# Reordering the query-block pairs inside each head's attention pipeline, with the matching schedule, buffer indexing and waits

A Trainium2 kernel in raw Bass, reviewed for correctness before it was run.

## The reference

~~~python
import jax, jax.numpy as jnp
from jax import lax
import numpy as np
D_MODEL = 1024
BATCH = 1
SEQ = 1024
DEPTH = 1
CHUNK = 64
Q_BLOCK = 128
HEAD_DIM = 64
N_SB_HEADS = 8
N_FOX_HEADS = 8
SB_WIDTH = N_SB_HEADS * HEAD_DIM
FOX_WIDTH = N_FOX_HEADS * HEAD_DIM
N_BRANCHES = 2
D_FF = 2816
CONV_WIDTH = 3
EPS = 1e-6
OFF_SB = 0
OFF_FOX = OFF_SB + 3 * SB_WIDTH
OFF_FORGET = OFF_FOX + 3 * FOX_WIDTH
OFF_GATE = OFF_FORGET + N_FOX_HEADS
IN_COLS = OFF_GATE + N_BRANCHES * D_MODEL
kernel_name = "hybrid_stickbreak_fox_convffn"
def rms_norm(x, g):
    xf = x.astype(jnp.float32)
    y = xf * lax.rsqrt(jnp.mean(xf * xf, axis=-1, keepdims=True) + EPS)
    return y.astype(x.dtype) * g
def split_heads(t, n_heads):
    b, s, _ = t.shape
    return t.reshape(b, s, n_heads, HEAD_DIM).transpose(0, 2, 1, 3)
def merge_heads(t):
    b, h, s, d = t.shape
    return t.transpose(0, 2, 1, 3).reshape(b, s, h * d)
def stick_breaking_attention(q, k, v):
    seq = q.shape[2]
    scale = HEAD_DIM ** -0.5
    outs = []
    for start in range(0, seq, Q_BLOCK):
        end = start + Q_BLOCK
        qb = q[:, :, start:end]
        kp, vp = k[:, :, :end], v[:, :, :end]
        z = jnp.einsum("bhqd,bhkd->bhqk", qb, kp).astype(jnp.float32) * scale
        q_pos = start + jnp.arange(Q_BLOCK)[:, None]
        k_pos = jnp.arange(end)[None, :]
        strict = k_pos < q_pos
        log_fail = jnp.where(strict, jax.nn.log_sigmoid(-z), 0.0)
        after = lax.cumsum(log_fail, axis=3, reverse=True) - log_fail
        w = jnp.where(strict, jnp.exp(jax.nn.log_sigmoid(z) + after), 0.0)
        outs.append(jnp.einsum("bhqk,bhkd->bhqd", w.astype(v.dtype), vp))
    return jnp.concatenate(outs, axis=2)
def forgetting_attention(q, k, v, log_f):
    seq = q.shape[2]
    scale = HEAD_DIM ** -0.5
    c = lax.cumsum(log_f, axis=2)
    outs = []
    for start in range(0, seq, Q_BLOCK):
        end = start + Q_BLOCK
        qb = q[:, :, start:end]
        kp, vp = k[:, :, :end], v[:, :, :end]
        z = jnp.einsum("bhqd,bhkd->bhqk", qb, kp).astype(jnp.float32) * scale
        z = z + c[:, :, start:end, None] - c[:, :, None, :end]
        q_pos = start + jnp.arange(Q_BLOCK)[:, None]
        k_pos = jnp.arange(end)[None, :]
        z = jnp.where(k_pos <= q_pos, z, -jnp.inf)
        p = jax.nn.softmax(z, axis=-1)
        outs.append(jnp.einsum("bhqk,bhkd->bhqd", p.astype(v.dtype), vp))
    return jnp.concatenate(outs, axis=2)
def causal_depthwise_conv(u, w, b):
    c = u.shape[-1]
    y = lax.conv_general_dilated(
        u, w.astype(u.dtype)[:, None, :],
        window_strides=(1,), padding=[(CONV_WIDTH - 1, 0)],
        dimension_numbers=("NWC", "WIO", "NWC"), feature_group_count=c)
    return y + b
def setup_inputs(seed: int = 0) -> dict:
    key = jax.random.key(seed)
    ks = jax.random.split(key, 16)
    nrm = lambda k, shape, fan_in: jax.random.normal(k, shape, jnp.float32) * fan_in ** -0.5
    gain = lambda k, shape: 1.0 + 0.1 * jax.random.normal(k, shape, jnp.float32)
    return {
        "x": jax.random.normal(ks[0], (BATCH, SEQ, D_MODEL), jnp.float32),
        "g_mix": gain(ks[1], (DEPTH, D_MODEL)),
        "w_in": nrm(ks[2], (DEPTH, D_MODEL, IN_COLS), D_MODEL),
        "b_forget": jax.random.uniform(ks[3], (DEPTH, N_FOX_HEADS), jnp.float32, 1.0, 5.0),
        "b_gate": 0.01 * jax.random.normal(ks[4], (DEPTH, N_BRANCHES * D_MODEL), jnp.float32),
        "g_q": gain(ks[5], (DEPTH, HEAD_DIM)),
        "g_k": gain(ks[6], (DEPTH, HEAD_DIM)),
        "w_o_sb": nrm(ks[7], (DEPTH, SB_WIDTH, D_MODEL), SB_WIDTH),
        "w_o_fox": nrm(ks[8], (DEPTH, FOX_WIDTH, D_MODEL), FOX_WIDTH),
        "w_out": nrm(ks[9], (DEPTH, D_MODEL, D_MODEL), D_MODEL),
        "g_ffn": gain(ks[10], (DEPTH, D_MODEL)),
        "w_up": nrm(ks[11], (DEPTH, D_MODEL, 2 * D_FF), D_MODEL),
        "conv_w": nrm(ks[12], (DEPTH, CONV_WIDTH, 2 * D_FF), CONV_WIDTH),
        "conv_b": 0.01 * jax.random.normal(ks[13], (DEPTH, 2 * D_FF), jnp.float32),
        "w_down": nrm(ks[14], (DEPTH, D_FF, D_MODEL), D_FF),
    }
def reference(x, g_mix, w_in, b_forget, b_gate, g_q, g_k, w_o_sb, w_o_fox, w_out,
              g_ffn, w_up, conv_w, conv_b, w_down):
    b, s, _ = x.shape
    for layer in range(DEPTH):
        h = rms_norm(x, g_mix[layer])
        proj = h @ w_in[layer]
        q_sb = split_heads(proj[..., OFF_SB:OFF_SB + SB_WIDTH], N_SB_HEADS)
        k_sb = split_heads(proj[..., OFF_SB + SB_WIDTH:OFF_SB + 2 * SB_WIDTH], N_SB_HEADS)
        v_sb = split_heads(proj[..., OFF_SB + 2 * SB_WIDTH:OFF_FOX], N_SB_HEADS)
        q_fx = split_heads(proj[..., OFF_FOX:OFF_FOX + FOX_WIDTH], N_FOX_HEADS)
        k_fx = split_heads(proj[..., OFF_FOX + FOX_WIDTH:OFF_FOX + 2 * FOX_WIDTH], N_FOX_HEADS)
        v_fx = split_heads(proj[..., OFF_FOX + 2 * FOX_WIDTH:OFF_FORGET], N_FOX_HEADS)
        q_fx = rms_norm(q_fx, g_q[layer])
        k_fx = rms_norm(k_fx, g_k[layer])
        f_logit = (proj[..., OFF_FORGET:OFF_GATE] + b_forget[layer]).astype(jnp.float32)
        log_f = jax.nn.log_sigmoid(f_logit).transpose(0, 2, 1)
        gates = jax.nn.sigmoid(proj[..., OFF_GATE:] + b_gate[layer]).reshape(b, s, N_BRANCHES, D_MODEL)
        y_sb = merge_heads(stick_breaking_attention(q_sb, k_sb, v_sb)) @ w_o_sb[layer]
        y_fx = merge_heads(forgetting_attention(q_fx, k_fx, v_fx, log_f)) @ w_o_fox[layer]
        mixed = gates[:, :, 0] * y_sb + gates[:, :, 1] * y_fx
        x = x + mixed @ w_out[layer]
        h = rms_norm(x, g_ffn[layer])
        u = causal_depthwise_conv(h @ w_up[layer], conv_w[layer], conv_b[layer])
        gate, val = u[..., :D_FF], u[..., D_FF:]
        x = x + (jax.nn.silu(gate) * val) @ w_down[layer]
    return x
_drawn_inputs = setup_inputs
def setup_inputs(seed=0):
    import zlib
    import numpy as np
    out = dict(_drawn_inputs(seed))
    spreads = {}
    factors = {'b_gate': 25.936, 'g_q': 3.476, 'g_k': 3.37, 'conv_b': 8.0}
    for name, (base, spread) in spreads.items():
        noise = np.random.default_rng([zlib.crc32(name.encode()), seed]).standard_normal(out[name].shape)
        drawn = base * np.exp(spread * noise) if base else spread * noise
        out[name] = __import__('jax').numpy.asarray(drawn.astype(out[name].dtype))
    for name, factor in factors.items():
        out[name] = (out[name] * factor).astype(out[name].dtype)
    return out
~~~

## The kernel before

This version passed the check below.

Parts that the change does not touch are left out, as marked.

~~~python
from contextlib import ExitStack
import concourse.bass as bass
from concourse import mybir
F32 = mybir.dt.float32
F32R = mybir.dt.float32r
ALU = mybir.AluOpType
ACT = mybir.ActivationFunctionType
P = 128
S = 1024
D = 1024
H = 8
HD = 64
FF = 2816
EPS = 1e-6
NEG = -1e30
KT = D // P
TB = S // P
HALF = 512
FT = FF // P
PAIRS = H // 2
OFF_FOX = 3 * H * HD
OFF_FORGET = 2 * OFF_FOX
OFF_GATE = OFF_FORGET + H
SB, FX = 0, 1
def after(eng, sem, value):
    if isinstance(value, int) and value <= 0:
        return
    eng.wait_ge(sem, value)
BLOCKS = 4 * TB
SLOTS = BLOCKS + 4
CHUNK_MMS = 3 * KT
CHUNKS = [dict(target=(FX, SB)[k // 6], c=k % 6, start=3 * k, slots=3 if k < 11 else 2) for k in range(12)]
def block_of(n):
    return n // TB, n % TB, (n // TB) % 2, n // (2 * TB)
def chunk_at(n):
    for k in CHUNKS:
        if 0 <= n - k["start"] < k["slots"]:
            per = CHUNK_MMS // k["slots"]
            return k["target"], k["c"], per * (n - k["start"]), per * (n - k["start"] + 1)
    return None
def copied_at(n):
    for k in CHUNKS:
        if n == k["start"] + k["slots"]:
            return k["target"], k["c"]
    return None
def make_schedule(last):
    groups, aux, e, g = [[] for _ in range(SLOTS)], [None] * SLOTS, 0, 0
    for n in range(SLOTS):
        k = n - n % 2
        if k >= 4:
            q = (k - 4) // 2
            p = q % (TB // 2)
            mine = range(p + 1)
            split = (p + 2) // 2
            for j in (mine[:split] if n % 2 == 0 else mine[split:]):
                groups[n].append(dict(e=e, g=g, q=q, p=p, j=j, unit=(2 * q) // TB))
                e, g = e + 1, g + 1
        done = copied_at(n)
        if done and (done[1] >= 4 or done[0] == FX) and not (last and done[0] == SB):
            aux[n] = dict(e=e, c=done[1], target=done[0])
            e += 1
    return groups, aux, e, g
SCHEDULES = {last: make_schedule(last) for last in (False, True)}
EVENTS, NGROUPS = SCHEDULES[False][2:]
assert EVENTS % 2 == 0 and NGROUPS % 2 == 0
PRO_EVENTS = 2
def v_event(aux, target, c):
    return next(a["e"] for a in aux if a and a["target"] == target and a["c"] == c)
def last_event_of_pair(groups, q):
    return max(g["e"] for gs in groups for g in gs if g["q"] == q)
def last_group_of_pair(groups, q):
    return max(g["g"] for gs in groups for g in gs if g["q"] == q)
def build(nc, x, g_mix, w_in, b_forget, b_gate, g_q, g_k, w_o_sb, w_o_fox, w_out, g_ffn, w_up,
          conv_w, conv_b, w_down, out):
    o_dram = nc.dram_tensor("attn_out_t", (2 * PAIRS * P, S), F32, kind="Internal").ap()
    cum_dram = nc.dram_tensor("neg_cum_forget", (H, S), F32, kind="Internal").ap()
    x2_dram = nc.dram_tensor("mid_residual", (S, D), F32, kind="Internal").ap()
    win_v = w_in[0].rearrange("(k p) n -> p k n", p=P)
    wup_v = w_up[0].rearrange("(k p) n -> p k n", p=P)
    wosb_v = w_o_sb[0].rearrange("(k p) n -> p k n", p=P)
    wofx_v = w_o_fox[0].rearrange("(k p) n -> p k n", p=P)
    with ExitStack() as whole:
        def maker(ctx):
            def sb(name, shape, dt=F32):
                return ctx.enter_context(nc.sbuf_tensor(name, shape, dt))
            def ps(name, shape=(P, S)):
                return ctx.enter_context(nc.psum_tensor(name, list(shape), F32))
            def sem(name):
                return ctx.enter_context(nc.semaphore(name))
            return sb, ps, sem
        sb, _, _ = maker(whole)
        ident = sb("ident", [P, P])
        head_ones = sb("head_ones", [P, P])
        mask_f = sb("mask_f", [P, 2, P])
        maskr = sb("maskr", [P, 2, P], F32R)
        identr = sb("identr", [P, P], F32R)
# ... lines 97 to 105 left out
        with ExitStack() as ctx:
# ... lines 107 to 187 left out
            def _(dve):
                dve.memset(eps_t[:], EPS).then_inc(eps_set, 1)
                dve.wait_ge(gain_in, 16)
                def norm(t, j):
# ... lines 192 to 195 left out
                    dve.scalar_tensor_tensor(out=xn[j][:], in0=xt[j][:], scalar=stat[:, 2, j:j + 1], in1=gain[:],
                                             op0=ALU.mult, op1=ALU.mult).then_inc(xn_done, 1)
                def low(t, j):
                    dve.wait_ge(hi_done, t + 1)
# ... lines 200 to 212 left out
                dve.wait_ge(small_in, 80)
                dve.tensor_scalar(gqk[:, 2:3], gqk[:, 0:1], HD ** -0.5, None, ALU.mult).then_inc(gq_done, 1)
            @block.tensor
            def _(pe):
# ... lines 217 to 234 left out
        with ExitStack() as ctx:
# ... lines 236 to 242 left out
            v = [sb(f"v{b}", [P, TB, 2, P], F32R) for b in range(2)]
            prob = [sb(f"prob{b}", [P, P * (b + 1)]) for b in range(TB)]
            pth = [sb(f"pth{j}", [P, HALF], F32R) for j in range(2)]
            ptl = [sb(f"ptl{j}", [P, HALF], F32R) for j in range(2)]
# ... lines 247 to 253 left out
            den = sb("den", [P, BLOCKS])
            rden = sb("rden", [P, BLOCKS])
            scores = [ps(f"scores{j}") for j in range(2)]
            turn_ps = [ps(f"turn{j}", (P, HALF)) for j in range(2)]
# ... lines 258 to 266 left out
            absd, expd, lned, summed, scanned = (sem(n) for n in ("absd", "expd", "lned", "summed", "scanned"))
            sb_w, fx_exp, inv_den, fx_w = (sem(n) for n in ("sb_w", "fx_exp", "inv_den", "fx_w"))
            pv_done, half_out, o_done = sem("pv_done"), sem("half_out"), sem("o_done")
            o_stored = sem("o_stored")
# ... lines 271 to 275 left out
            def ordinal(i, target, c):
                return 8 + 12 * i + c + (6 if target == SB else 0)
            def qk_ordinal(i, target, c):
                return 4 + 8 * i + c + (4 if target == SB else 0)
            @block.sync
            def _(sp):
                def load(w, slot, col):
                    after(sp, w_low, w - 1)
                    sp.dma_start(raw[slot][:], win_v[:, :, bass.ds(col, P)]).then_inc(raw_in[slot], 16)
                def double_k(br, f):
                    sp.wait_ge(qk_low, f + 1)
                    sp.wait_ge(qk_high, f + 1)
                    for t in (kh, kl):
                        sp.dma_start(t[br][0][HD:P, :].bitcast(F32), t[br][0][0:HD, :].bitcast(F32)).then_inc(k_doubled[br], 16)
                        sp.dma_start(t[br][1][0:HD, :].bitcast(F32), t[br][1][HD:P, :].bitcast(F32)).then_inc(k_doubled[br], 16)
                def store(i, br):
                    sp.wait_ge(o_done, 16 * i + 8 * (br + 1))
                    sp.dma_start(o_dram[bass.ds((i + PAIRS * br) * P, P), :], ost[:]).then_inc(o_stored, 16)
                load(0, 0, OFF_FORGET)
                load(1, 1, 0)
# ... lines 296 to 299 left out
                sp.wait_ge(fgd, 4)
                sp.dma_start(cum_dram[:, :], prob[7][0:H, :]).then_inc(cum_stored, 16)
                double_k(SB, 3)
                sp.wait_ge(cum_stored, 16)
                def iteration(i, last):
                    w = 4 + 6 * i
                    load(w + 2, 0, OFF_FOX + 2 * H * HD + i * P)
                    after(sp, fx_w, 16 * i)
                    for h in range(2):
                        sp.dma_start(cumf[h][:], cum_dram[bass.ds(2 * i + h, 1), :].to_broadcast([P, S])).then_inc(cum_in, 16)
# ... lines 310 to 342 left out
            def _(pe):
# ... lines 344 to 349 left out
                        kt, kind = n // 3, n % 3
                        stat_ = wl if kind == 2 else wh
                        mov = hTl if kind == 1 else hTh
                        mm = pe.matmul(proj[:], stat_[slot][:, kt, :], mov[:, kt, t], start=(n == 0), stop=(n == CHUNK_MMS - 1))
                    if hi == CHUNK_MMS:
                        mm.then_inc(proj_done, 1)
                def turn_free(e, i):
                    after(pe, turned_h, PRO_EVENTS + EVENTS * i + max(e - 1, 0))
                    after(pe, turned_l, PRO_EVENTS + EVENTS * i + max(e - 1, 0))
                def turn_v(k, e):
                    pe.wait_ge(staged, k + 1)
                    for j in range(4):
                        mm = pe.transpose(turn_ps[e % 2][:, j * P:(j + 1) * P], stage[:, j * P:(j + 1) * P], ident[:])
                    mm.then_inc(turned, 1)
                for w in range(4):
                    for c in range(2):
                        k = 2 * w + c
                        multiply(k, w % 2, w, c, 0, CHUNK_MMS)
                        if w == 3:
                            turn_v(k, c)
                def iteration(i, last):
                    groups, aux = SCHEDULES[last][:2]
                    pending = None
                    def weigh(g):
                        slot, h, br = g["g"] % 2, g["unit"] % 2, g["unit"] // 2
                        pe.wait_ge(turned_h, PRO_EVENTS + EVENTS * i + g["e"] + 1)
                        pe.wait_ge(turned_l, PRO_EVENTS + EVENTS * i + g["e"] + 1)
                        if g["j"] == 0:
                            after(pe, o_done, 16 * i + g["q"])
                        diag = g["j"] == g["p"]
                        for kb in range(2):
                            for pt in (pth, ptl):
                                first = g["j"] == 0 and kb == 0 and pt is pth
                                final = diag and kb == 1 and pt is ptl
                                if diag and kb == 1:
                                    mm = pe.matmul(pv[:, P:2 * P], v[br][:, 2 * g["j"] + kb, h, :],
                                                   pt[slot][:, 2 * P:3 * P], start=False, stop=final)
                                else:
                                    mm = pe.matmul(pv[:, 0:2 * P], v[br][:, 2 * g["j"] + kb, h, :],
                                                   pt[slot][:, 2 * P * kb:2 * P * kb + 2 * P], start=first, stop=False)
                        mm.then_inc(pv_done, 1)
                    def score(n):
                        if n < BLOCKS:
                            unit, b, h, br = block_of(n)
                            if b == 0 and h == 0:
                                if br == SB:
                                    pe.wait_ge(qk_low, 8 * i + 4)
                                    pe.wait_ge(qk_high, 8 * i + 4)
                                else:
                                    pe.wait_ge(qk_low, qk_ordinal(i, FX, 3) + 1)
                                    pe.wait_ge(qk_high, qk_ordinal(i, FX, 3) + 1)
                                pe.wait_ge(k_doubled[br], 64 * i + 64)
                            after(pe, score_used, BLOCKS * i + max(n - 1, 0))
                            width = P * (b + 1)
                            for c0 in range(0, width, HALF):
                                c1 = min(c0 + HALF, width)
                                o = scores[n % 2]
                                q_t = qs[br][h][:, b * P:(b + 1) * P]
                                pe.matmul(o[:, c0:c1], q_t, kh[br][h][:, c0:c1], start=True, stop=False)
                                mm = pe.matmul(o[:, c0:c1], q_t, kl[br][h][:, c0:c1], start=False, stop=(c1 < width))
                            mm = pe.matmul(o[:, width - P:width], identr[:], maskr[:, br, :], start=False, stop=True)
                            mm.then_inc(scored, 1)
                    def project(chunk, part, parts):
                        if chunk:
                            target, c, lo, hi = chunk
                            tile = (0 if target == FX else 3) + c // 2
                            cut = [lo + (hi - lo) * p // parts for p in (part, part + 1)]
                            multiply(ordinal(i, target, c), tile % 2, 4 + 6 * i + tile, c, *cut)
                    for n in range(SLOTS):
                        chunk = chunk_at(n)
                        if last and chunk and chunk[0] == SB:
                            chunk = None
                        for g in groups[n]:
                            blk = 2 * g["q"] + 1
                            if blk < 2 * TB:
                                pe.wait_ge(sb_w, 16 * i + blk + 1)
                            else:
                                pe.wait_ge(fx_w, 16 * i + blk - 15)
                            turn_free(g["e"], i)
                            o, col = turn_ps[g["e"] % 2], 0
                            for kb in (2 * g["j"], 2 * g["j"] + 1):
                                for b in (2 * g["p"], 2 * g["p"] + 1):
                                    if kb <= b:
                                        mm = pe.transpose(o[:, col:col + P], prob[b][:, kb * P:(kb + 1) * P], ident[:])
                                        col += P
                            mm.then_inc(turned, 1)
                            if pending is not None:
                                weigh(pending)
                            pending = g
# ... lines 439 to 457 left out
            def _(act):
# ... lines 459 to 478 left out
                for c in range(2):
                    t = slice(HALF * c, HALF * c + HALF)
                    act.wait_ge(proj_done, c + 1)
                    act.activation(prob[6][0:H, 0:HALF] if c == 0 else prob[5][0:H, 0:HALF], proj[0:H, :], ACT.Identity, bias=bfc[:, 0:1]).then_inc(staged, 1)
                act.wait_ge(staged, 2)
                for c in range(2):
                    xg = prob[6][0:H, 0:HALF] if c == 0 else prob[5][0:H, 0:HALF]
                    act.activation(prob[7][0:H, HALF * c:HALF * c + HALF], xg, ACT.Abs).then_inc(fg, 1)
                act.wait_ge(fg, 2)
                act.activation(prob[7][0:H, :], prob[7][0:H, :], ACT.Exp, scale=-1.0).then_inc(fg, 1)
                act.wait_ge(fg, 3)
                act.activation(prob[7][0:H, :], prob[7][0:H, :], ACT.Ln, bias=1.0).then_inc(fg, 1)
                for c in range(6):
                    k = 2 + c
# ... lines 493 to 499 left out
                def iteration(i, last):
# ... lines 501 to 507 left out
                    for n in range(SLOTS + 1):
                        gs = groups[n] if n < SLOTS else []
                        copied = copied_at(n)
                        if copied and not (last and copied[0] == SB):
                            target, c = copied
                            k = ordinal(i, target, c)
                            e_before = 0
                            if c == 5:
                                e_before = e0 + v_event(aux, target, 4) + 1
                            elif c == 0:
                                if target == FX:
                                    e_before = e0
                                else:
                                    e_before = e0 + v_event(aux, FX, 5) + 1
                            stage_copy(k, c, HD ** -0.5 if (target == SB and c < 2) else 1.0,
                                       qk_ordinal(i, target, min(c, 4)), e_before)
                        if n >= 6 and n % 2 == 0:
                            q = (n - 6) // 2
                            h = (2 * q // TB) % 2
                            act.wait_ge(pv_done, NGROUPS * i + last_group_of_pair(groups, q) + 1)
                            after(act, o_done, 16 * i + max(q - 1, 0))
                            src, dst = (slice(HD, P), slice(0, HD)) if h == 0 else (slice(0, HD), slice(HD, P))
                            act.activation(otmp[q % 2][dst, :], pv[src, 0:2 * P], ACT.Copy).then_inc(half_out, 1)
                        if copied and copied[0] == FX and copied[1] < 4:
                            act.wait_ge(staged, ordinal(i, *copied) + 1)
                            act.activation(sqt[:], stage[:], ACT.Square).then_inc(squared, 1)
                        fin = copied_at(n - 1) if n else None
                        if fin and last and fin[0] == SB:
                            fin = None
                        fin_e = aux[n - 1]["e"] if fin and aux[n - 1] else None
                        if fin and fin[0] == FX and fin[1] < 4:
                            act.wait_ge(turned, e0 + fin_e + 1)
                            act.activation(sqt[:], turn_ps[fin_e % 2][:], ACT.Ln, scale=1.0 / HD, bias=eps_t[:, 0:1]).then_inc(turned_h, 1)
                            act.wait_ge(turned_h, e0 + fin_e + 1)
                            act.activation(sqt[:], sqt[:], ACT.Exp, scale=-0.5).then_inc(inv_rms, 1)
                        if fin and fin[1] >= 4:
                            act.wait_ge(turned, e0 + fin_e + 1)
                            after(act, pv_done, NGROUPS * i + (0 if fin[0] == FX else NGROUPS // 2))
                            v_high(fin[0], fin[1], fin_e)
                        if n < BLOCKS:
                            unit, b, h, br = block_of(n)
                        if gs:
                            group_high(gs[0])
                        if n < 2 * TB:
                            pr, s = prob[b], scores[n % 2]
                            act.wait_ge(scored, BLOCKS * i + n + 1)
                            after(act, turned, e0 + (last_event_of_pair(groups, n // 2 - 4) + 1 if n >= TB else 0))
                            if n == 5:
                                act.wait_ge(cum_stored, 16)
                            act.activation(pr[:], s[:, 0:P * (b + 1)], ACT.Abs).then_inc(absd, 1)
                            act.wait_ge(absd, 16 * i + n + 1)
                            act.activation(pr[:], pr[:], ACT.Exp, scale=-1.0).then_inc(expd, 1)
                            for g in gs[1:]:
                                group_high(g)
                            act.wait_ge(expd, 16 * i + n + 1)
                            act.activation(pr[:], pr[:], ACT.Ln, bias=1.0).then_inc(lned, 1)
                        else:
                            for g in gs[1:]:
                                group_high(g)
                        if 1 <= n <= 2 * TB:
                            pb = prob[(n - 1) % TB]
                            act.wait_ge(score_used, BLOCKS * i + n)
                            act.activation(pb[:], pb[:], ACT.Exp).then_inc(sb_w, 1)
                        if 2 * TB <= n < BLOCKS:
                            act.wait_ge(score_used, BLOCKS * i + n + 1)
                            act.activation(prob[b][:], prob[b][:], ACT.Exp, scale=-1.0, bias=row_max[:, n:n + 1],
                                           accum_out=den[:, n:n + 1]).then_inc(fx_exp, 1)
                        if fin:
                            target, c = fin
                            if c < 4:
                                if c == 0:
                                    after(act, scored, BLOCKS * i + (0 if target == FX else 16))
                                if target == FX:
                                    act.wait_ge(turned_l, e0 + fin_e + 1)
                                else:
                                    act.wait_ge(staged, ordinal(i, target, c) + 1)
                                split_high(target, c, qk_ordinal(i, target, c))
                with act.Fori(0, PAIRS - 1) as i:
                    iteration(i, False)
                iteration(PAIRS - 1, True)
            @block.vector
            def _(dve):
                dve.memset(eps_t[:], EPS).then_inc(eps_set, 1)
                def split_low(target, c):
                    t = slice(HALF * (c % 2), HALF * (c % 2) + HALF)
                    hi = qs[target] if c < 2 else kh[target]
                    lo = qs[target] if c < 2 else kl[target]
                    a, b = slice(0, HD), slice(HD, P)
                    dve.tensor_tensor(lo[0][b if c < 2 else a, t], stage[a, :], hi[0][a, t].bitcast(F32), ALU.subtract)
                    dve.tensor_tensor(lo[1][a if c < 2 else b, t], stage[b, :], hi[1][b, t].bitcast(F32), ALU.subtract).then_inc(qk_low, 1)
                def v_low(target, c, e):
                    t = slice(4 * (c % 2), 4 * (c % 2) + 4)
                    for h in range(2):
                        d = dve.tensor_tensor(v[target][:, t, h, HD:P],
                                              turn_ps[e % 2][:].rearrange("p (t h c) -> p t h c", h=2, c=HD)[:, :, h, :],
                                              v[target][:, t, h, 0:HD].bitcast(F32), ALU.subtract)
                    d.then_inc(turned_l, 1)
                for c in range(2):
                    xg = prob[6][0:H, 0:HALF] if c == 0 else prob[5][0:H, 0:HALF]
                    dve.wait_ge(fg, 2)
                    dve.tensor_scalar(xg, xg, 0.0, None, ALU.min).then_inc(fgd, 1)
                dve.wait_ge(fg, 4)
                dve.wait_ge(fgd, 2)
                dve.tensor_tensor_scan(prob[7][0:H, 0:HALF], prob[7][0:H, 0:HALF], prob[6][0:H, 0:HALF], 0.0, ALU.add, ALU.subtract).then_inc(fgd, 1)
                dve.wait_ge(fgd, 3)
                dve.tensor_tensor_scan(prob[7][0:H, HALF:S], prob[7][0:H, HALF:S], prob[5][0:H, 0:HALF], prob[7][0:H, HALF - 1:HALF], ALU.add, ALU.subtract).then_inc(fgd, 1)
                for c in range(6):
                    if c < 4:
                        dve.wait_ge(qk_high, c + 1)
                        split_low(SB, c)
                    else:
                        dve.wait_ge(turned_h, c - 4 + 1)
                        v_low(SB, c, c - 4)
                def iteration(i, last):
                    groups, aux = SCHEDULES[last][:2]
                    e0 = PRO_EVENTS + EVENTS * i
                    def group_low(g):
                        w = (4 if g["j"] < g["p"] else 3) * P
                        dve.wait_ge(turned_h, e0 + g["e"] + 1)
                        dve.tensor_tensor(ptl[g["g"] % 2][:, 0:w], turn_ps[g["e"] % 2][:, 0:w],
                                          pth[g["g"] % 2][:, 0:w].bitcast(F32), ALU.subtract).then_inc(turned_l, 1)
                    for n in range(SLOTS + 1):
                        gs = groups[n] if n < SLOTS else []
                        if n >= 6 and n % 2 == 0:
                            q = (n - 6) // 2
                            h, br, p = (2 * q // TB) % 2, q // 8, q % (TB // 2)
                            r = slice(0, HD) if h == 0 else slice(HD, P)
                            dve.wait_ge(half_out, 16 * i + q + 1)
                            if q % 8 == 0:
                                after(dve, o_stored, 32 * i + 16 * br)
                            dve.tensor_tensor(ost[r, 2 * P * p:2 * P * (p + 1)], pv[r, 0:2 * P], otmp[q % 2][r, :], ALU.add).then_inc(o_done, 1)
                        if n < BLOCKS:
                            unit, b, h, br = block_of(n)
                        if 2 * TB < n <= BLOCKS:
                            m = n - 1
                            f = m - 2 * TB
                            dve.wait_ge(fx_exp, 16 * i + f + 1)
                            dve.reciprocal(rden[:, m:m + 1], den[:, m:m + 1]).then_inc(inv_den, 1)
                            dve.wait_ge(inv_den, 16 * i + f + 1)
                            dve.tensor_scalar(prob[m % TB][:], prob[m % TB][:], rden[:, m:m + 1], None, ALU.mult).then_inc(fx_w, 1)
                        fin = copied_at(n - 1) if n else None
                        if fin and last and fin[0] == SB:
                            fin = None
                        fin_e = aux[n - 1]["e"] if fin and aux[n - 1] else None
                        def finish_aux():
                            if not fin:
                                return
                            target, c = fin
                            if c >= 4:
                                dve.wait_ge(turned_h, e0 + fin_e + 1)
                                v_low(target, c, fin_e)
                            elif target == FX:
                                dve.wait_ge(inv_rms, 4 * i + c + 1)
                                dve.scalar_tensor_tensor(out=stage[:], in0=stage[:], scalar=gqk[:, 2:3] if c < 2 else gqk[:, 1:2],
                                                         in1=sqt[:], op0=ALU.mult, op1=ALU.mult).then_inc(turned_l, 1)
                        finish_aux()
                        if gs:
                            group_low(gs[0])
                        if n < 2 * TB:
                            pr, s, w = prob[b], scores[n % 2], P * (b + 1)
                            dve.wait_ge(lned, 16 * i + n + 1)
                            dve.scalar_tensor_tensor(out=pr[:], in0=s[:, 0:w], scalar=0.0, in1=pr[:], op0=ALU.max, op1=ALU.add).then_inc(summed, 1)
                            for g in gs[1:]:
                                group_low(g)
                            dve.wait_ge(summed, 16 * i + n + 1)
                            dve.tensor_tensor_scan(pr[:, ::-1], pr[:, ::-1], pr[:, ::-1], 0.0, ALU.add, ALU.bypass).then_inc(scanned, 1)
                            dve.wait_ge(scanned, 16 * i + n + 1)
                            dve.tensor_tensor(pr[:], s[:, 0:w], pr[:], ALU.subtract).then_inc(score_used, 1)
                        elif n < BLOCKS:
                            w = P * (b + 1)
                            dve.wait_ge(scored, BLOCKS * i + n + 1)
                            dve.wait_ge(turned, e0 + last_event_of_pair(groups, n // 2 - 4) + 1)
                            if b == 0 and h == 0:
                                dve.wait_ge(cum_in, 32 * i + 32)
                            dve.memset(tick[:, n:n + 1], 0.0)
                            dve.tensor_tensor_reduce(out=prob[b][:], in0=scores[n % 2][:, 0:w], in1=cumf[h][:, 0:w], scale=-1.0,
                                                     scalar=3.0e38, op0=ALU.add, op1=ALU.min,
                                                     accum_out=row_max[:, n:n + 1]).then_inc(score_used, 1)
                            for g in gs[1:]:
                                group_low(g)
                        else:
                            for g in gs[1:]:
                                group_low(g)
                        if fin and fin[1] < 4:
                            dve.wait_ge(qk_high, qk_ordinal(i, *fin) + 1)
                            split_low(*fin)
                with dve.Fori(0, PAIRS - 1) as i:
                    iteration(i, False)
                iteration(PAIRS - 1, True)
        mixing = whole.enter_context(ExitStack())
        sbm, _, _ = maker(mixing)
        mix = sbm("mix", [P, KT, S])
        with ExitStack() as ctx:
            sb, ps, sem = maker(ctx)
            raw = [sb(f"raw3{j}", [P, KT, P]) for j in range(2)]
            wh = [sb(f"wh3{j}", [P, KT, P], F32R) for j in range(2)]
            wl = [sb(f"wl3{j}", [P, KT, P], F32R) for j in range(2)]
            oh = sb("oh", [P, KT, S], F32R)
            ol = sb("ol", [P, KT, S], F32R)
            sig = [sb(f"sig{b}", [P, S]) for b in range(2)]
            gate_ps = [ps(f"gate{b}") for b in range(2)]
            y_ps = [ps(f"y{b}") for b in range(2)]
            o_in = [sem(f"o_in{j}") for j in range(2)]
            o_high, o_low = sem("o_high"), sem("o_low")
            raw_in = [sem(f"raw3_in{j}") for j in range(2)]
            w_high, w_low, w_used = sem("w3_high"), sem("w3_low"), sem("w3_used")
            gated, y_done = sem("gate_done"), sem("y_done")
            sig_done, mulled, mixed = sem("sig_done"), sem("mulled"), sem("mixed")
            block = ctx.enter_context(nc.Block())
            @block.sync
            def _(sp):
                def gate(m, b, slot):
                    sp.dma_start(raw[slot][:], win_v[:, :, bass.ds(OFF_GATE + D * b + m * P, P)]).then_inc(raw_in[slot], 16)
                def branches(m, slot):
                    sp.dma_start(raw[slot][:, 0:4, :], wosb_v[:, :, bass.ds(m * P, P)]).then_inc(raw_in[slot], 16)
                    sp.dma_start(raw[slot][:, 4:8, :], wofx_v[:, :, bass.ds(m * P, P)]).then_inc(raw_in[slot], 16)
                def weights(m, j):
# ... lines 725 to 757 left out
            def _(pe):
                def product(o, slot, kts, first_kt, mh, ml):
                    for kt in kts:
                        for stat_, mov in ((wh, mh), (wh, ml), (wl, mh)):
                            for c in range(2):
                                mm = pe.matmul(o[:, HALF * c:HALF * c + HALF], stat_[slot][:, kt, :],
                                               mov[:, kt, HALF * c:HALF * c + HALF],
                                               start=(kt == kts[0] and stat_ is wh and mov is mh),
                                               stop=(kt == kts[-1] and stat_ is wl))
                    return mm
                def output_tile(m, j):
                    for b in range(2):
# ... lines 770 to 802 left out
            def _(dve):
# ... lines 804 to 806 left out
                def output_tile(m):
                    dve.wait_ge(w_used, 3 * m + 3)
                    for b in range(2):
                        dve.wait_ge(sig_done, 2 * m + b + 1)
                        dve.tensor_tensor(sig[b][:], sig[b][:], y_ps[b][:], ALU.mult).then_inc(mulled, 1)
                    dve.wait_ge(mulled, 2 * m + 2)
                    dve.tensor_tensor(mix[:, bass.ds(m, 1), :].rearrange("p a b -> p (a b)"), sig[0][:], sig[1][:], ALU.add).then_inc(mixed, 1)
                with dve.Fori(0, KT) as m:
                    output_tile(m)
        with ExitStack() as ctx:
# ... lines 817 to 932 left out
            def _(dve):
# ... lines 934 to 941 left out
                def norm(t, j, turn):
# ... lines 943 to 949 left out
                    dve.scalar_tensor_tensor(out=xn[j][:], in0=xt[j][:], scalar=stat[:, 2, j:j + 1], in1=gain[:],
                                             op0=ALU.mult, op1=ALU.mult).then_inc(xn_done, 1)
                def mix_low(t, j):
                    dve.wait_ge(m_high, t + 1)
# ... lines 954 to 978 left out
        with ExitStack() as ctx:
# ... lines 980 to 1054 left out
            def _(dve):
                def tile(f, j):
                    for c in range(2):
                        dve.wait_ge(tap2, 2 * f + c + 1)
                        dve.scalar_tensor_tensor(out=u[j][c][:, 1:S], in0=u_ps[j][c][:, 0:S - 1], scalar=cols[:, 1, bass.ds(f + c * FT, 1)],
                                                 in1=u[j][c][:, 1:S], op0=ALU.mult, op1=ALU.add).then_inc(tap1, 1)
                        dve.wait_ge(tap1, 2 * f + c + 1)
                        dve.scalar_tensor_tensor(out=u[j][c][:, 2:S], in0=u_ps[j][c][:, 0:S - 2], scalar=cols[:, 0, bass.ds(f + c * FT, 1)],
                                                 in1=u[j][c][:, 2:S], op0=ALU.mult, op1=ALU.add).then_inc(tap0, 1)
                    dve.wait_ge(silu_done, f + 1)
                    dve.wait_ge(tap0, 2 * f + 2)
                    dve.tensor_tensor(act_t[:, bass.ds(f, 1), :].rearrange("p a b -> p (a b)"), u[j][0][:], u[j][1][:], ALU.mult).then_inc(act_done, 1)
                with dve.Fori(0, FT // 2) as i:
                    tile(2 * i, 0)
                    tile(2 * i + 1, 1)
        with ExitStack() as ctx:
# ... lines 1071 to 1083 left out
            QT = HALF // P
# ... lines 1085 to 1177 left out
_INS = ["x", "g_mix", "w_in", "b_forget", "b_gate", "g_q", "g_k", "w_o_sb", "w_o_fox", "w_out",
        "g_ffn", "w_up", "conv_w", "conv_b", "w_down"]
def kernel(**inputs):
# ... lines 1181 to 1185 left out
    for name in _INS:
        a = np.ascontiguousarray(inputs[name])
        arrays[f"in_{name}"] = a
        args.append(nc.dram_tensor(f"in_{name}", a.shape, mybir.dt.from_np(a.dtype), kind="ExternalInput").ap())
    out = nc.dram_tensor("out", (1, S, D), F32, kind="ExternalOutput").ap()
    build(nc, *args, out)
    r = run_bass_kernel_spmd(nc, [arrays], core_ids=[0])
    return r.results[0]["out"]
~~~

## The change

Each head's eight query blocks are processed as four pairs. The pairs used to run in ascending causal length; they now run in the order given by `PAIR_ORDER = (0, 3, 1, 2)`, so the longest pair no longer sits at the end of a head. Slot numbering, score counts and `scores` parity stay keyed to the slot `n`, while the physical block `b` and pair `p` are looked up through the table. Places that derived a block from `n` by arithmetic, or recognised a first block by `b == 0 and h == 0`, are rewritten to match.

~~~diff
--- before.py
+++ after.py
@@ -26,13 +26,14 @@
     if isinstance(value, int) and value <= 0:
         return
     eng.wait_ge(sem, value)
 BLOCKS = 4 * TB
+PAIR_ORDER = (0, 3, 1, 2)
 SLOTS = BLOCKS + 4
 CHUNK_MMS = 3 * KT
 CHUNKS = [dict(target=(FX, SB)[k // 6], c=k % 6, start=3 * k, slots=3 if k < 11 else 2) for k in range(12)]
 def block_of(n):
-    return n // TB, n % TB, (n // TB) % 2, n // (2 * TB)
+    return n // TB, 2 * PAIR_ORDER[n % TB // 2] + n % 2, (n // TB) % 2, n // (2 * TB)
 def chunk_at(n):
     for k in CHUNKS:
         if 0 <= n - k["start"] < k["slots"]:
             per = CHUNK_MMS // k["slots"]
@@ -48,9 +49,9 @@
     for n in range(SLOTS):
         k = n - n % 2
         if k >= 4:
             q = (k - 4) // 2
-            p = q % (TB // 2)
+            p = PAIR_ORDER[q % (TB // 2)]
             mine = range(p + 1)
             split = (p + 2) // 2
             for j in (mine[:split] if n % 2 == 0 else mine[split:]):
                 groups[n].append(dict(e=e, g=g, q=q, p=p, j=j, unit=(2 * q) // TB))
@@ -390,9 +391,9 @@
                         mm.then_inc(pv_done, 1)
                     def score(n):
                         if n < BLOCKS:
                             unit, b, h, br = block_of(n)
-                            if b == 0 and h == 0:
+                            if n % (2 * TB) == 0:
                                 if br == SB:
                                     pe.wait_ge(qk_low, 8 * i + 4)
                                     pe.wait_ge(qk_high, 8 * i + 4)
                                 else:
@@ -551,9 +552,9 @@
                         if n < 2 * TB:
                             pr, s = prob[b], scores[n % 2]
                             act.wait_ge(scored, BLOCKS * i + n + 1)
                             after(act, turned, e0 + (last_event_of_pair(groups, n // 2 - 4) + 1 if n >= TB else 0))
-                            if n == 5:
+                            if n == 2 * min(PAIR_ORDER.index(3), PAIR_ORDER.index(2)):
                                 act.wait_ge(cum_stored, 16)
                             act.activation(pr[:], s[:, 0:P * (b + 1)], ACT.Abs).then_inc(absd, 1)
                             act.wait_ge(absd, 16 * i + n + 1)
                             act.activation(pr[:], pr[:], ACT.Exp, scale=-1.0).then_inc(expd, 1)
@@ -564,9 +565,9 @@
                         else:
                             for g in gs[1:]:
                                 group_high(g)
                         if 1 <= n <= 2 * TB:
-                            pb = prob[(n - 1) % TB]
+                            pb = prob[block_of(n - 1)[1]]
                             act.wait_ge(score_used, BLOCKS * i + n)
                             act.activation(pb[:], pb[:], ACT.Exp).then_inc(sb_w, 1)
                         if 2 * TB <= n < BLOCKS:
                             act.wait_ge(score_used, BLOCKS * i + n + 1)
@@ -629,9 +630,9 @@
                     for n in range(SLOTS + 1):
                         gs = groups[n] if n < SLOTS else []
                         if n >= 6 and n % 2 == 0:
                             q = (n - 6) // 2
-                            h, br, p = (2 * q // TB) % 2, q // 8, q % (TB // 2)
+                            h, br, p = (2 * q // TB) % 2, q // 8, PAIR_ORDER[q % (TB // 2)]
                             r = slice(0, HD) if h == 0 else slice(HD, P)
                             dve.wait_ge(half_out, 16 * i + q + 1)
                             if q % 8 == 0:
                                 after(dve, o_stored, 32 * i + 16 * br)
@@ -643,9 +644,10 @@
                             f = m - 2 * TB
                             dve.wait_ge(fx_exp, 16 * i + f + 1)
                             dve.reciprocal(rden[:, m:m + 1], den[:, m:m + 1]).then_inc(inv_den, 1)
                             dve.wait_ge(inv_den, 16 * i + f + 1)
-                            dve.tensor_scalar(prob[m % TB][:], prob[m % TB][:], rden[:, m:m + 1], None, ALU.mult).then_inc(fx_w, 1)
+                            pb = prob[block_of(m)[1]]
+                            dve.tensor_scalar(pb[:], pb[:], rden[:, m:m + 1], None, ALU.mult).then_inc(fx_w, 1)
                         fin = copied_at(n - 1) if n else None
                         if fin and last and fin[0] == SB:
                             fin = None
                         fin_e = aux[n - 1]["e"] if fin and aux[n - 1] else None
@@ -676,9 +678,9 @@
                         elif n < BLOCKS:
                             w = P * (b + 1)
                             dve.wait_ge(scored, BLOCKS * i + n + 1)
                             dve.wait_ge(turned, e0 + last_event_of_pair(groups, n // 2 - 4) + 1)
-                            if b == 0 and h == 0:
+                            if n == 2 * TB:
                                 dve.wait_ge(cum_in, 32 * i + 32)
                             dve.memset(tick[:, n:n + 1], 0.0)
                             dve.tensor_tensor_reduce(out=prob[b][:], in0=scores[n % 2][:, 0:w], in1=cumf[h][:, 0:w], scale=-1.0,
                                                      scalar=3.0e38, op0=ALU.add, op1=ALU.min,
~~~

## The check

The check is the build for the chip, then a run in the instruction-level simulator with its race detector on. The run must end, and the outputs must be finite and agree with the reference within bounds. The ways it can end:

A. it passes
B. a data race: two accesses to the same memory (SBUF, PSUM or DRAM) that nothing orders, a PSUM bank conflict among them
C. a semaphore race: a wait that different increments can meet, or an increment or clear that is not ordered with a wait and can change what the wait sees
D. deadlock or hang: instructions wait on each other for ever, whether the build finds the cycle, the simulator stops, or the run times out
E. NaN or inf turns up in an output or on the way
F. wrong values: finite, but they differ from the reference by more than the check allows
G. a read of memory that was never written or still holds another tile's data, or an access out of bounds
H. the build refuses the kernel: no space, an operand or instruction that the hardware rules do not allow, or a check of the builder such as low-precision accumulation
I. the chip stops the program with an error

## The review, before the run

**Block and pair mapping.** `block_of` now gives b = 0,1,6,7,2,3,4,5 within a head. `make_schedule` gives p = 0,3,1,2 for q%4 = 0..3. Groups for pair q run at slots 2q+4 and 2q+5, and its blocks are slots 2q and 2q+1, so the two tables agree. The output column `ost[r, 2 * P * p:...]` uses the same table.

**Counts.** Groups per head stay 1+4+2+3 = 10, so NGROUPS = 40. With 8 auxiliary events, EVENTS = 48. Both are even, so `turn_ps` and `pth` parity survives the loop edge. `NGROUPS // 2` = 20 still covers exactly the SB groups guarding the `v[SB]` overwrite.

**`prob` reuse.** Each b returns exactly eight slots later. The waits on `last_event_of_pair(groups, n // 2 - 4)` name the pair in the same position of the previous head, which is the same p. For n < 8, ACT waits for `turned` ≥ e0, which covers every event of the previous trip. The second SB exponential uses `block_of(n - 1)[1]` and the FX scaling uses `block_of(m)[1]`. No direct `% TB` index into `prob` remains in the code shown.

**Prologue scratch in `prob[5..7]`.** The first of these tiles to be rewritten is now `prob[6]`, at n = 2. The wait evaluates to 2·min(1, 3) = 2 and precedes the Abs. `cum_stored` follows `fgd` ≥ 4, so both DVE scans and the DMA read of `prob[7]` are finished. SP issues that DMA before entering the loop, so the earlier wait adds no cycle.

**First-block waits.** `n % (2 * TB) == 0` and `n == 2 * TB` select the same slots as before, since pair 0 is still first. The q/k waits cover all four chunks, so block 6 at slot 2 reads finished q and k. Both `cumf` rows are awaited at n = 16.

**V readiness.** FX V's second half is the auxiliary event of slot 18, consumed in slot 19. The first FX group is in slot 20. Its `weigh` waits on later counts of `turned_h` and `turned_l`, so pair 3 coming early still sees all of V. SB V finishes as the last event of the previous trip or in the prologue.

**Deadlock (least trusted place).** New combinations appear at slots 6 and 15: two groups plus an auxiliary event, with n < 16, where ACT does the second group only after `scored`. The numbers for slot 6 are groups e2 and e3, auxiliary e4.
- PE transposes e2, weighs the pending group (releasing ACT's `pv_done` wait), then transposes e3, which needs only events up to e1.
- `weigh` of e2 needs ACT and DVE to handle `gs[0]`; both do so before any wait on slot 6's score.
- e4's `turn_free` needs only events up to e2, so it does not wait for e3.
- In slot 7, e6 needs e4, which ACT's Ln and DVE's `finish_aux` complete before their group work.

Slot 15 (e17, e18, auxiliary e19) closes the same way. Slot 16's `pv_done` wait is released after PE transposes its single group.

**PSUM.** `turn_free` keeps event e off a bank until e-2 is consumed by both engines. `pv` restarts only after `o_done` ≥ 16i+q, and ACT's read precedes DVE's through `half_out`. `scores` still alternates on n%2 behind `score_used`.

**Shapes.** Diagonal groups still pack three blocks and others four, and `group_low` takes its width from `g["p"]`. Score width, `prob` width and scan width all use the same b.

**Store.** It waits for all eight pairs of a branch, so pair order inside the branch does not matter. Arithmetic per row is unchanged.

What remains is untouched code not shown: the tail of PE's slot loop, and `group_high`. Either would matter only if it assumed p = q%4.

Chances: A 93%, B 2%, C 1%, D 2%, E 0.3%, F 1%, G 0.3%, H 0.3%, I 0.1%.
Forecast: A.

## The result

The version passed the check.

## An earlier try

An earlier version of this change read memory that it had not written, or went out of bounds:

~~~text
RuntimeError: Attempt to read data for sbuf tensor prob2 (id: 47) accessed memory that's uninitialized
~~~

From that version to this one:

~~~diff
--- before.py
+++ after.py
@@ -547,32 +547,32 @@
                             v_high(fin[0], fin[1], fin_e)
                         if n < BLOCKS:
                             unit, b, h, br = block_of(n)
                         if gs:
                             group_high(gs[0])
                         if n < 2 * TB:
                             pr, s = prob[b], scores[n % 2]
                             act.wait_ge(scored, BLOCKS * i + n + 1)
                             after(act, turned, e0 + (last_event_of_pair(groups, n // 2 - 4) + 1 if n >= TB else 0))
-                            if n == 2 * PAIR_ORDER.index(3):
+                            if n == 2 * min(PAIR_ORDER.index(3), PAIR_ORDER.index(2)):
                                 act.wait_ge(cum_stored, 16)
                             act.activation(pr[:], s[:, 0:P * (b + 1)], ACT.Abs).then_inc(absd, 1)
                             act.wait_ge(absd, 16 * i + n + 1)
                             act.activation(pr[:], pr[:], ACT.Exp, scale=-1.0).then_inc(expd, 1)
                             for g in gs[1:]:
                                 group_high(g)
                             act.wait_ge(expd, 16 * i + n + 1)
                             act.activation(pr[:], pr[:], ACT.Ln, bias=1.0).then_inc(lned, 1)
                         else:
                             for g in gs[1:]:
                                 group_high(g)
                         if 1 <= n <= 2 * TB:
-                            pb = prob[(n - 1) % TB]
+                            pb = prob[block_of(n - 1)[1]]
                             act.wait_ge(score_used, BLOCKS * i + n)
                             act.activation(pb[:], pb[:], ACT.Exp).then_inc(sb_w, 1)
                         if 2 * TB <= n < BLOCKS:
                             act.wait_ge(score_used, BLOCKS * i + n + 1)
                             act.activation(prob[b][:], prob[b][:], ACT.Exp, scale=-1.0, bias=row_max[:, n:n + 1],
                                            accum_out=den[:, n:n + 1]).then_inc(fx_exp, 1)
                         if fin:
                             target, c = fin
                             if c < 4:
@@ -639,19 +639,20 @@
                             dve.tensor_tensor(ost[r, 2 * P * p:2 * P * (p + 1)], pv[r, 0:2 * P], otmp[q % 2][r, :], ALU.add).then_inc(o_done, 1)
                         if n < BLOCKS:
                             unit, b, h, br = block_of(n)
                         if 2 * TB < n <= BLOCKS:
                             m = n - 1
                             f = m - 2 * TB
                             dve.wait_ge(fx_exp, 16 * i + f + 1)
                             dve.reciprocal(rden[:, m:m + 1], den[:, m:m + 1]).then_inc(inv_den, 1)
                             dve.wait_ge(inv_den, 16 * i + f + 1)
-                            dve.tensor_scalar(prob[m % TB][:], prob[m % TB][:], rden[:, m:m + 1], None, ALU.mult).then_inc(fx_w, 1)
+                            pb = prob[block_of(m)[1]]
+                            dve.tensor_scalar(pb[:], pb[:], rden[:, m:m + 1], None, ALU.mult).then_inc(fx_w, 1)
                         fin = copied_at(n - 1) if n else None
                         if fin and last and fin[0] == SB:
                             fin = None
                         fin_e = aux[n - 1]["e"] if fin and aux[n - 1] else None
                         def finish_aux():
                             if not fin:
                                 return
                             target, c = fin
                             if c >= 4:
~~~

## Which parts matter

Each of these was run through the same check:

- the change without its part at lines 34 to 52 (from `return n // TB, n % TB, (n // TB) % 2, n // (2 * TB)`) of the kernel before: gave wrong values ("output 0 (1, 1024, 1024): relative error 6.769e-01 (under 2e-2 is asked for); farthest at (0, 832, 59): 1.3824453353881836 for -3.9432177543640137")
- the change without its part at lines 647 to 680 (from `dve.tensor_scalar(prob[m % TB][:], prob[m % TB][:], rden[:, m:m + 1], `) of the kernel before: failed with a data race ("RaceCondition: Single-core race (core 0) / WRITE(prob6) without proper synchronization with prior op READ(prob6) which is PE instruction #728, but this WRITE is only synchronized with PE instructions through #719. / Prior Instruction I-1669 :  PE Matmult wait:S[turned_l]>=R[PE_tmp_1651] out=[dt.float32@turn1_set:[[512, 128], [1, 128]]] in=[dt.float32@ident_set:[[128, 128], [1, 128]], dt.float32@prob6_set+512:[[896, 128], [1, 128]]] start_tensor_calc=True stop_tensor_calc=True is_transpose=True tile_size=(128, 128) tile_position=(0, 0) ")

## Why

The change separates two numbers that used to agree: the slot's place in its head, `n % TB`, and the block `b`. It holds because the blocks' and pairs' counts, parities and wait values keep to `n`, to `q` or to the event and group numbers `e` and `g` that every engine reads from the same schedule, while in the code shown the block numbers that pick `prob` tiles, query and key ranges and output columns go through `PAIR_ORDER`.

**Tile of an earlier slot.** Blocks now come as 0, 1, 6, 7, 2, 3, 4, 5 within a head. Slot 2 works in `prob[6]`, yet `(n - 1) % TB` at n = 3 gives `prob[2]`, which is first written in slot 4. The earlier try still had `pb = prob[(n - 1) % TB]`, and the simulator stopped on "sbuf tensor prob2 ... uninitialized". The same try also had the old index in the DVE scaling, but that first runs at n = 17, after `prob[2]` has been written. `prob[block_of(n - 1)[1]]` names the right tile.

**The FX scaling.** The run without the part at lines 647 to 680 puts `prob[m % TB]` back and fails with a race: a write to `prob6` against a PE transpose reading `prob6`. The arithmetic fits. For m = 22 the block is 4, but `m % TB` is 6, and block 6 of that head is read by PE in slots 22 and 23. The DVE write comes at n = 23. The same pattern occurs at m = 30 in slots 30 and 31. Semaphore `fx_w` says a slot is scaled; it protects nothing if the wrong tile was touched. The other line of that part, `if n == 2 * TB`, picks the same slot as the old test, because pair 0 is still first.

**The three copies of the order.** `block_of`, `make_schedule` and the DVE column `p` in `ost[r, 2 * P * p:2 * P * (p + 1)]` must agree. With the first two put back, pair 3 is computed at q % 4 = 3 but stored in pair 2's columns, pair 2 in pair 1's, and pair 1 in pair 3's. That run gave finite wrong values with relative error 6.769e-01. Its farthest row, 832, lies in pair 3's rows 768 to 1023, which then hold pair 1's result.

**Reuse of `prob`.** `last_event_of_pair(groups, n // 2 - 4)` names the same position in the head before, hence the same p. A block's tile therefore still comes back exactly eight slots later, and the wait needed no edit.

**Prologue scratch.** `prob[5]`, `prob[6]` and `prob[7]` hold the forget gates, and SP stores `prob[7]` to `cum_dram`. The first of them to be rewritten is now `prob[6]`, at n = 2. The wait evaluates to 2·min(1, 3) = 2. The earlier try's `2 * PAIR_ORDER.index(3)` is also 2, so the `min` changes nothing for this order. By the code shown, leaving `n == 5` would have put ACT's own wait on `cum_stored` after its write of `prob[7]` in slot 3; this was not run.

**Counts.** A head still has 1 + 4 + 2 + 3 = 10 groups, so NGROUPS is 40 and EVENTS is 48. Both are even, so slot parity survives the loop edge, and `NGROUPS // 2` still marks the end of the SB groups.

**Order of engines.** Slots 6 and 15 now hold two groups and an auxiliary event while ACT still waits on `scored`. The run ended, so these combinations did not deadlock in it.

**Not settled.** No run shows the effect of the `n == 5` edit, of the `score` test or of the DVE `p` line alone. No time is shown, so whether the order helps is open.

## On a chip

No run on a chip is shown. The change leaves each row's arithmetic as it was, but the margin to the bound there is open, and so is any gain in time.

## The review in hindsight

The forecast was right. The step that decided it was the search for places that derive a block from the slot: "No direct `% TB` index into `prob` remains in the code shown." The earlier try and the run without lines 647 to 680 both failed on exactly such an index, one as an uninitialised read and one as a race. The comparison of `block_of`, `make_schedule` and the `ost` column covered the third failing run.

The failures of the other versions lie elsewhere than the review's stated doubt. The review named deadlock as "least trusted place" and gave it the most numbers, while the stale index got two sentences without an example. Every failure shown, each in a version other than the one reviewed, lies in indexing or in tables that disagree, and none is a hang. Working one slot, such as n = 3 giving `prob[2]` against `prob[6]`, would have shown how sharp that risk was. The count for the scratch wait, "2·min(1, 3) = 2", was correct.

## What to carry to other kernels

When a loop's order becomes a table, search every engine's code for arithmetic that recovers the old index from the trip number, including `n - 1` and `m` forms for work finished a slot later. Evaluate each at one trip where the table differs. A missed one can show up as an uninitialised read or a data race, although every semaphore count is right. Check also that the producer, the schedule and the place where results are stored use the same table: when they disagreed here, the values came out finite and wrong, and the run failed on the values and not on a race.
